# A change to a kernel

A Trainium2 kernel in raw Bass. Each change is traced through the code before it is run; then its result is given, and at the end why.

## The inputs

From the reference program:

~~~python
D_MODEL = 1024
BATCH = 1
SEQ = 512
DEPTH = 2
N_MIXERS = 2
RMS_EPS = 1e-6
L2_EPS = 1e-6
GDN_HEADS = 8
GDN_DK = 128
GDN_DV = 128
GDN_CONV = 4
GDN_CHUNK = 64
GDN_QK_WIDTH = GDN_HEADS * GDN_DK
GDN_V_WIDTH = GDN_HEADS * GDN_DV
GDN_IN_WIDTH = 2 * GDN_QK_WIDTH + 2 * GDN_V_WIDTH + 2 * GDN_HEADS
DIL_GROUPS = ((128, 1), (512, 4), (2048, 16))
N_DIL_GROUPS = 3
DIL_HEADS_PER_GROUP = 8
DIL_HEAD_DIM = 64
DIL_TOTAL_HEADS = N_DIL_GROUPS * DIL_HEADS_PER_GROUP
DIL_IN_WIDTH = 3 * DIL_TOTAL_HEADS * DIL_HEAD_DIM
DIL_OUT_WIDTH = DIL_HEADS_PER_GROUP * DIL_HEAD_DIM
ALIBI_MAX_BIAS = 8.0
FFN_HIDDEN = -(-8 * D_MODEL // (3 * 256)) * 256
GRID_W = 64
CTX_LEN = 256
HEAD_DIM = 64
NA_HEADS = 6
NA_WIN_R = 8
NA_WIN_C = 16
SG_GROUPS = 4
SG_CHUNK = 128
GQA_Q_HEADS = 6
GQA_KV_HEADS = 2
Q_BLOCK = 128
ROPE_THETA = 10000.0
D_A = NA_HEADS * HEAD_DIM
D_B = SG_GROUPS * HEAD_DIM
D_C = GQA_Q_HEADS * HEAD_DIM
D_MIX = D_A + D_B + D_C
D_KV_C = GQA_KV_HEADS * HEAD_DIM
N_MOD = 6
def setup_inputs(seed=0):
    out = dict(first_inputs(seed))
    for name, value in second_inputs(seed + 1).items():
        if name != "x":
            out[name + "_2"] = value
    return out
def setup_inputs(seed=0):
    import zlib
    import numpy as np
    out = dict(_drawn_inputs(seed))
    spreads = {}
    factors = {'norm_mix': 4.924,
     'norm_ffn': 4.906,
     'gdn_norm_w': 8.0,
     'dil_q_norm': 8.0,
     'dil_k_norm': 8.0,
     'b_mod_2': 3.411,
     'rpb_2': 40.598,
     'b_s_2': 31.312,
     'g_sgu_2': 31.084,
     'g_q_2': 8.0,
     'g_k_2': 8.0,
     'g_out_2': 8.0}
    for name, (base, spread) in spreads.items():
        noise = np.random.default_rng([zlib.crc32(name.encode()), seed]).standard_normal(out[name].shape)
        drawn = base * np.exp(spread * noise) if base else spread * noise
        out[name] = jnp.asarray(drawn.astype(out[name].dtype))
    for name, factor in factors.items():
        out[name] = (out[name] * factor).astype(out[name].dtype)
    return out
~~~

## The kernel

This version passes the check below. Parts that the changes do not touch are left out, as marked.

~~~python
from contextlib import ExitStack
from functools import partial
import numpy as np
import concourse.bass as bass
from concourse import mybir
F32 = mybir.dt.float32
F32R = mybir.dt.float32r
ALU = mybir.AluOpType
ACT = mybir.ActivationFunctionType
AX = mybir.AxisListType.X
M, A_, SUB = ALU.mult, ALU.add, ALU.subtract
S, LC, D = 512, 256, 1024
# ... lines 13 to 19 left out
C_NMIX, C_NFFN, C_GNW, C_CONV, C_DQ, C_DK, C_ALOG, C_DT = 0, 16, 32, 33, 129, 130, 131, 132
C_C, C_BMOD, C_GQ, C_GK, C_GOUT, C_LN, C_BS = 133, 149, 245, 247, 249, 265, 329
NCOL = 337
K_ID, K_ONE, K_BONE, K_EPS, K_SEL, K_SUM, K_RES = 0, 128, 256, 384, 389, 391, 398
# ... lines 24 to 30 left out
def constants():
# ... lines 32 to 60 left out
    for query, key in ((0, 0), (16, 8), (48, 32)):
        c, cc = query + i % 16, key + np.arange(256)[None, :] % 32
# ... lines 63 to 89 left out
    def at(self, *name):
        if self.counting and name not in self.stands:
            return None, 0
        return self.stands[name]
# ... lines 94 to 96 left out
    def done(self, *name):
        self.n += 16
        self.book.stands[name] = (self.sem, self.n)
        return self.sem, 16
# ... lines 101 to 107 left out
    def done(self, *name):
        self.n += 1
        self.book.note(name, self.sem, self.n)
        return self.sem, 1
    def mark(self, *name):
        self.book.note(name, self.sem, self.n)
    def wait_ge(self, sem, n):
        if n and self.seen.get(id(sem), 0) < n:
            self.seen[id(sem)] = n
            self.e.wait_ge(sem, n)
# ... lines 118 to 133 left out
        before, self.held[s] = self.held[s], name
        self.slot[name] = s
        return self.tiles[s], before
    def of(self, *name):
        return self.tiles[self.slot.get(name, 0)]
class Piece:
    def __init__(self, tag, n, load, col, kt, width, streams, final, evac, tok=False, fourth=False):
        self.tag, self.n, self.load, self.col, self.kt, self.width = tag, n, load, col, kt, width
# ... lines 142 to 156 left out
        self.key, self.hi, self.lo, self.n = key, hi, lo, n
# ... lines 158 to 205 left out
    def __init__(self, tag, streams, ready, scale, shift, gain=None, key=None, h=None, hi=None, lo=None):
        self.tag, self.streams, self.ready, self.scale, self.shift = tag, streams, ready, scale, shift
        self.gain, self.key, self.h, self.hi, self.lo = gain, key, h, hi, lo
# ... lines 209 to 212 left out
def build(nc, a, out):
    ctx = ExitStack()
    with ctx:
        def sb(name, shape):
            return ctx.enter_context(nc.sbuf_tensor(name, shape, F32))
        def sem(name):
            return ctx.enter_context(nc.semaphore(name))
# ... lines 220 to 225 left out
        X = sb("X", [128, 8, S])
        KC = sb("KC", [128, K_RES])
# ... lines 228 to 237 left out
        H = U[:, 0:4096].rearrange("p (a b) -> p a b", a=8)
# ... lines 239 to 244 left out
        e1, e64, ea2, one1, e128 = (KC[:, K_EPS + n:K_EPS + n + 1] for n in range(5))
        def col(n):
            return COL[:, n:n + 1]
# ... lines 248 to 257 left out
        at = book.at
# ... lines 259 to 266 left out
        PS = Ring(banks)
# ... lines 268 to 276 left out
        def bank(*name):
            ps, before = PS.take(*name)
            if before:
                pe.wait_ge(*at("ps", *before))
            return ps
# ... lines 282 to 293 left out
        def tp(outs):
            for o, i in outs:
                k = i.shape[0]
                x = pe.e.transpose(o, i, ident[0:k, 0:k])
            return x
        def activate(o, i, fn, **kw):
            if fn in (ACT.Exp, ACT.Ln) and act.table != "log":
                act.e.preload_act_table_set("natural_log_exp_and_others")
                act.table = "log"
            elif fn in (ACT.Silu, ACT.Gelu_apprx_tanh, ACT.Sigmoid):
                act.table = "other"
            return act.e.activation(o, i, fn, **kw)
        def act_square(src, n, *name):
# ... lines 307 to 309 left out
            activate(q[:, 0:n], src, ACT.Square).then_inc(*act.done("square", *name))
# ... lines 311 to 320 left out
        def act_rstd(n, scale, eps, *name):
            rr, before = RR.take(*name)
            act.wait_ge(*at("sum", *name))
            if before:
                act.wait_ge(*at("rr read", *before))
            activate(rr[:, 0:n], PS.of(*name)[:, 0:n], ACT.Ln, scale=scale, bias=eps).then_inc(*act.done("ps", *name))
            act.wait_ge(*at("ps", *name))
            activate(rr[:, 0:n], rr[:, 0:n], ACT.Exp, scale=-0.5).then_inc(*act.done("rstd", *name))
        def act_parts(key, hi, src, ks, ready):
            for k in ks:
                act.wait_ge(*at(*ready, k))
                activate(hi[:, k, :], src[:, k, :], ACT.Copy).then_inc(*act.done("x hi", key, k))
# ... lines 333 to 336 left out
        def dve_part(key, hi, lo, src, k):
            dve.wait_ge(*at("x hi", key, k))
            dve.e.tensor_tensor(lo[:, k, :], src[:, k, :], hi[:, k, :], SUB).then_inc(*dve.done("x lo", key, k))
        def dve_parts(key, hi, lo, src, kt):
            for k in range(kt):
                dve_part(key, hi, lo, src, k)
        def dve_rms_parts(tag, w, key, hi, lo, src):
            dve.wait_ge(*at("rstd", tag))
            for k in range(9):
                if k < 8:
                    dve.e.scalar_tensor_tensor(src[:, k, :], X[:, k, :], col(w + k), RR.of(tag)[:, 0:S], M, M).then_inc(
# ... lines 348 to 355 left out
        def columns(tag, c0, c1, kt, streams, evac):
            out_ = []
            for c in range(c0, c1, 512):
                w = min(512, c1 - c)
                out_ += [Piece(tag, (c - c0) // 128 + j, (tag, (c - c0) // 512), j, kt, 128, streams,
                               j == w // 128 - 1, evac) for j in range(w // 128)]
            return out_
# ... lines 363 to 383 left out
        def pe_products(pieces, wh, lead=1, between={}):
            for p in pieces:
                WH_OF[p.tag] = wh
            head = pieces[:lead]
            last = [s for s, x in enumerate(head[0].streams) if x][0]
            for what, p, n, s in steps(pieces, lead):
                if what == "evac":
                    if p.evac.pe:
                        p.evac.pe(n, s, PS.of(*product_name(p, n, s)), product_name(p, n, s))
                    continue
                if what == "split":
                    continue
                if p.tok:
                    pe_token_products(p, view(wh_of(p)[:, 0:int(np.prod(p.shape()))], p.shape()),
                                      p.pick(ring_lo[WSLOT.of(p.load)]))
                    pe_read(p)
                    continue
                early = lead > 1 and p in head
                group = [p] if not early else head if p is head[-1] else []
                for g in group:
                    bank(*product_name(g, g.n, s))
                    if early:
                        PS.keep(*product_name(g, g.n, s))
                    pe.wait_ge(*at("w lo", g.tag, g.n))
                for k in range(p.kt):
                    for g in group:
                        t = pe_tile(g, s, PS.of(*product_name(g, g.n, s)), k)
                        if k == p.kt - 1:
# ... lines 412 to 417 stand in the diff
                    if s == (last if early else g.ends_on()):
                        pe_read(g)
        def pe_read(p):
            pe.mark("wh read", p.tag, p.n)
            if p.final:
                pe.mark("ring read", p.load)
        def pe_token_products(p, hi, lo):
# ... lines 425 to 445 left out
        def act_split(p, wh):
            t, before = wh.take(p.tag, p.n)
            hi = view(t[:, 0:int(np.prod(p.shape()))], p.shape())
            act.wait_ge(*at("filled", p.load))
            if before:
                act.wait_ge(*at("wh read", *before))
            activate(hi, p.pick(ring[WSLOT.of(p.load)]), ACT.Copy).then_inc(*act.done("w hi", p.tag, p.n))
        def dve_split(p, wh):
            i = WSLOT.of(p.load)
            hi = view(wh.of(p.tag, p.n)[:, 0:int(np.prod(p.shape()))], p.shape())
            dve.wait_ge(*at("w hi", p.tag, p.n))
            dve.e.tensor_tensor(p.pick(ring_lo[i]), p.pick(ring[i]), hi, SUB).then_inc(*dve.done("w lo", p.tag, p.n))
        def act_products(pieces, wh, ahead=0, lead=1, taken=(), behind={}):
            for what, p, n, s in steps(pieces, lead):
                if what == "split" and p not in pieces[:ahead]:
                    act_split(p, wh)
                    if pieces.index(p) in behind:
                        behind[pieces.index(p)]()
                elif what == "evac" and p.evac.act and (p.tag, n, s) not in taken:
                    p.evac.act(n, s, PS.of(*product_name(p, n, s)), product_name(p, n, s))
        def dve_products(pieces, wh, ahead=0, lead=1):
            for what, p, n, s in steps(pieces, lead):
                if what == "split" and p not in pieces[:ahead]:
                    dve_split(p, wh)
                elif what == "evac" and p.evac.dve:
                    p.evac.dve(n, s, PS.of(*product_name(p, n, s)), product_name(p, n, s))
# ... lines 472 to 479 left out
            dve.e.tensor_tensor(X[:, n, :], X[:, n, :], ps, A_).then_inc(*dve.done("ps", *name))
# ... lines 481 to 527 left out
        def act_ffn_w_in(tag, c, ps=(0, 1)):
            for p in ps:
# ... lines 530 to 532 left out
                activate(WI[p][0], ffn_in_half(tag, c, p, ring), ACT.Copy).then_inc(*act.done("wi hi", tag, c, p))
        def dve_ffn_w_in(tag, c, ps=(0, 1), final=True):
            for p in ps:
                dve.wait_ge(*at("wi hi", tag, c, p))
                dve.e.tensor_tensor(WI[p][1], ffn_in_half(tag, c, p, ring), WI[p][0], SUB).then_inc(
# ... lines 538 to 540 left out
        def act_ffn_w_out(tag, c):
            act.wait_ge(*at("filled", (tag, "out", c // 2)))
            if c == 10:
                act.wait_ge(*at("gate up", tag, 10))
            elif c:
                act.wait_ge(*at("down", tag, c - 1))
            activate(WO(c)[0], ffn_out_half(tag, c, ring), ACT.Copy).then_inc(*act.done("wo hi", tag, c))
        def dve_ffn_w_out(tag, c):
            dve.wait_ge(*at("wo hi", tag, c))
            dve.e.tensor_tensor(WO(c)[1], ffn_out_half(tag, c, ring), WO(c)[0], SUB).then_inc(*dve.done("wo lo", tag, c))
# ... lines 551 to 557 left out
        def pe_ffn(tag, ns, then=None, mid={}, between={}, last=None):
# ... lines 559 to 639 left out
        def dve_ffn_gate(tag, ns, c, j, s):
# ... lines 641 to 646 left out
            dve.e.tensor_tensor(g[:, 0:n], SQ.of("gate", *name)[:, 0:n], PS.of("ffn", *name, 1)[:, 0:n], M).then_inc(
# ... lines 648 to 651 left out
            dve.e.tensor_tensor(lo, g[:, 0:n], hi, SUB).then_inc(*dve.done("tg read", *name))
# ... lines 653 to 659 left out
        def act_ffn(tag, ns, then=None, early=None, mid={}, taken=(), inner={}, outer={}):
# ... lines 661 to 685 left out
        def dve_ffn(tag, ns, take_out, then=None, early=None, mid={}, taken=(), last=None, inner={}):
# ... lines 687 to 723 left out
        def act_ffn1(tag, before, then=None, early=None, mid={}):
# ... lines 725 to 729 left out
        def pool_ffn1(tag, before, mid={}):
# ... lines 731 to 734 left out
        def pe_ffn1(tag, then=None, mid={}, last=None):
            pe_ffn(tag, [S], then, mid, {}, last)
        def dve_ffn1(tag, before, l, then=None, early=None, mid={}, last=None):
# ... lines 738 to 802 left out
        def dve_norm_weights(N, P):
            J = N.J
            if N.gain is not None:
                dve.wait_ge(*at("norm sums", N.tag))
                dve.e.reduce_sum(P.g5s, P.g5, AX).then_inc(*dve.done("norm sum", N.tag))
            dve.wait_ge(*at("norm weights", N.tag))
            for s in N.streams:
                dve.e.tensor_tensor(P.cbr[s][:, :, 2 * J:3 * J], P.cb[s][:, :, 0:J], P.cbr[s][:, :, 0:J], SUB).then_inc(
                    *dve.done("norm column", N.tag, s))
        def pe_norm_columns(N, P):
# ... lines 813 to 818 left out
            if N.gain is not None:
                ps = bank("consts", N.tag)
                pe.wait_ge(*at("norm sum", N.tag))
                pe.e.matmul(ps[:, 0:5], ones, P.g5s, start=True, stop=True).then_inc(*pe.done("consts", N.tag))
        def act_norm_columns(N, P):
            J = N.J
            for s in N.streams:
                for i in range(2):
                    act.wait_ge(*at("columns", N.tag, s, i))
                    activate(P.ct[s][0:3 * J, 512 * i:512 * i + 512], PS.of("columns", N.tag, s, i)[0:3 * J, :],
                             ACT.Copy).then_inc(*act.done("ps", "columns", N.tag, s, i))
        def dve_norm_consts(N):
# ... lines 831 to 838 left out
            dve.e.tensor_tensor(CS[:, 7:8], CS[:, 4:5], CS[:, 6:7], SUB).then_inc(*dve.done("consts there", N.tag))
# ... lines 840 to 858 left out
        def act_sums(N, s):
# ... lines 860 to 864 left out
            activate(rr[:, 0:n], PS.of("stat", N.tag, s)[:, 0:n], ACT.Copy).then_inc(*act.done("ps", "stat", N.tag, s))
# ... lines 866 to 876 left out
        def norm_rows(eng, N, s, part):
# ... lines 878 to 887 left out
            def parts(i, j):
# ... lines 889 to 891 left out
                eng.e.tensor_tensor(RWR[s][:, :, j:2 * j], v, RWR[s][:, :, 0:j], SUB).then_inc(
# ... lines 893 to 1063 left out
        def pe_attention(tag, steps_, side, ready):
            for nm in ready:
                pe.wait_ge(*at(*nm))
            for n in range(len(steps_) + 3):
# ... lines 1068 to 1089 left out
                if n >= 3:
                    m = n - 3
                    ps = bank(tag, m, "value")
                    for e, job in enumerate(steps_[m]):
                        vals = job[1]
# ... lines 1095 to 1180 left out
        def sp_mod(l, c):
            fill_cols(("mod", l, c), a["w_mod"][l][:, c * 512:(c + 1) * 512], 8, 512)
# ... lines 1183 to 1225 left out
        GC, BT, EG, KB, GL, TL, CD = (arena(o_ + 32 * n, 4, 8) for n in range(7))
# ... lines 1227 to 1307 left out
        def pe_gates_turned():
            ps, pb = bank("gates turned"), bank("beta turned")
# ... lines 1310 to 1316 left out
        def dve_gates_turned():
            ps, pb = PS.of("gates turned"), PS.of("beta turned")
# ... lines 1319 to 1343 left out
        def qkv_pieces(hg):
            out_ = []
# ... lines 1346 to 1407 left out
        def pe_heads(hg, i):
# ... lines 1409 to 1412 left out
            if 5 <= i <= 8:
# ... lines 1414 to 1417 left out
                pg, pb = bank("g row", hg, h), bank("beta row", hg, h)
# ... lines 1419 to 1641 left out
        def act_gdn(hg):
# ... lines 1643 to 1650 left out
            for c in range(4):
                act.wait_ge(*at("k turned", hg, c))
                for h in range(4):
                    activate(hs4(kbe[:, c, :], h), hs4(PS.of("k turned", hg, c), h), ACT.Copy,
                             scale=KB[:, c, h0 + h:h0 + h + 1]).then_inc(*act.done("k beta decayed", hg, c, h))
# ... lines 1656 to 1768 left out
        QD, KD, VD = arena(0, 12, 512), arena(6144, 12, 512), arena(12288, 4, 1536)
# ... lines 1770 to 1803 left out
        def dil_pieces():
            out_ = columns("dil q", 0, 1536, 8, [h_dil], head_norm(QD, col(C_DQ), 1.0, e64))
# ... lines 1806 to 1918 left out
                dve.e.tensor_copy(ROWS_[0:8, :], ps[0:8, :]).then_inc(*dve.done("ps", "dil meet", z, 0))
# ... lines 1920 to 1923 left out
                dve.e.tensor_copy(SB_[z], p2).then_inc(*dve.done("ps", "dil meet", z, 1))
# ... lines 1925 to 1941 left out
                dve.e.tensor_copy(ROWS_[0:4, :], ps[0:4, :]).then_inc(*dve.done("ps", "dil meet", z, 2))
# ... lines 1943 to 1947 left out
        def act_dil_meet(z):
            act.wait_ge(*at("dil d", z, 1))
            activate(SC_[z], SC_[z], ACT.Exp).then_inc(*act.done("dil e", z))
# ... lines 1951 to 2011 left out
        def act_dil_bias(h):
            act.wait_ge(*at("di"))
            for g, (o0, o1) in enumerate(((0, 256), (256, 384), (384, 512))):
                slope = float(2.0 ** (-8.0 * (g * 8 + h + 1) / 24))
                activate(BI[h % 4][:, o0:o1], DI[:, o0:o1], ACT.Copy, scale=slope).then_inc(
# ... lines 2017 to 2070 left out
        def act_dil_out():
            for p in dil_out_pieces()[0:2]:
                act_split(p, WHDO)
            for j in range(4):
                act.wait_ge(*at("dil o", j))
                activate(f_hi[:, j, :], PS.of("dil o", j), ACT.Copy).then_inc(*act.done("x hi", "o dil", j))
            act_products(dil_out_pieces(), WHDO, 2, 2)
        def dve_dil_out():
            for p in dil_out_pieces()[0:2]:
                dve_split(p, WHDO)
            for j in range(4):
                dve.wait_ge(*at("x hi", "o dil", j))
                dve.e.tensor_tensor(f_lo[:, j, :], PS.of("dil o", j), f_hi[:, j, :], SUB).then_inc(
# ... lines 2084 to 2086 left out
        XC = view(U[:, UN - 2048:UN], (8, LC))
        HC = view(U[:, UN - 4096:UN - 2048], (8, LC))
# ... lines 2089 to 2095 left out
        QA, QAX, KA, KAX = take(3, S), take(3, LC), take(3, S), take(3, LC)
        VA, VAX = take(4, 384), take(2, 384)
        ZB, ZBX = take(4, 512), take(2, 512)
        QC, QCX, KCx, KCX = take(3, S), take(3, LC), take(1, S), take(1, LC)
        VC, VCX = take(4, 128), take(2, 128)
# ... lines 2101 to 2112 left out
        STS, SG, SCR = take(6, 24), take(24), take(384)
        assert spare + 4096 + 2048 + 3072 <= 4096 + AMAX
        MASK, CO, SI, RM = NM[:, 0:768], NM[:, 768:1280], NM[:, 1280:1792], NM[:, 1792:1920]
        HP = [[view(ru(o, 8 * n), (8, n)) for o in (hi, lo)]
              for hi, lo, n in ((spare, 0, S), (spare + 4096, UN - 4096, LC))]
        XS, HS, NS2 = [X, XC], [H, HC], [S, LC]
        OT = H[:, :, :].rearrange("p a b -> p (a b)").rearrange("p (a b) -> p a b", a=4)
        OTX = HC.rearrange("p a b -> p (a b)").rearrange("p (a b) -> p a b", a=2)
        OTS = [OT, OTX]
        MGv = [part_views(4096, 20480, 8, S), part_views(8192, 10240, 8, LC)]
        WHM, WHO = [wh_ring(spare + 6144, i) for i in ((0, 1, 2), (2, 1, 0))], [wh_ring(24576) for _ in range(2)]
# ... lines 2124 to 2138 left out
        def gated(l, g, ready, N, then={}):
            def on_dve(n, s, ps, name):
# ... lines 2141 to 2143 left out
                dve.e.scalar_tensor_tensor(x, ps[:, 0:NS2[s]], MODS[l][:, 8 * g + n, s:s + 1], x, M, A_).then_inc(
# ... lines 2145 to 2152 left out
        def streams(l):
            out_ = [Stream((("ln mix", l), s), rows_of(HP[s][0], 8), rows_of(HP[s][1], 8), NS2[s]) for s in range(2)]
            return out_, (out_ if l == 0 else out_[:1])
        def store(dsts, scale=1.0):
            def on_act(n, s, ps, name):
                act.wait_ge(*at(*name))
                activate(dsts[s][:, n, :], ps[:, 0:dsts[s].shape[2]], ACT.Copy, scale=scale).then_inc(
                    *act.done("ps", *name))
            return Evac(act=on_act)
        def store_queries(n, s, ps, name):
# ... lines 2163 to 2165 left out
            activate(QA[:, n, :].rearrange("p (j r c) -> p j r c", j=4, r=8),
                     ps.rearrange("p (r j c) -> p j r c", r=8, j=4), ACT.Copy, scale=0.125).then_inc(
# ... lines 2168 to 2174 left out
        def turned(l):
# ... lines 2176 to 2188 left out
            def on_dve(n, s, ps, name):
                dst, w = place(n, s), NS2[s]
                rr = RR.of("head", name)[:, 0:w]
                dve.wait_ge(*at("rstd", "head", name))
                dve.e.scalar_tensor_tensor(dst, ps[:, 0:w], col((C_GQ if n < 3 else C_GK) + l), rr, M, M).then_inc(
# ... lines 2194 to 2204 left out
        def in_pieces(l):
            both, qs = streams(l)
            out_ = columns(("ka", l), 0, 384, 8, both, store((KA, KAX)))
# ... lines 2208 to 2241 left out
        def act_ctx_mid():
            N = N_IN[0]
            def load():
                act.wait_ge(*at("end", "dil out", "pe"))
                act.e.dma_start(XC, a["ctx"]).then_inc(*lane("xc").done("xc in"))
            def squares():
                act_norm_columns(N, P_FFN)
                act.wait_ge(*at("xc in"))
                for k in range(8):
                    activate(HC[:, k, :], XC[:, k, :], ACT.Square).then_inc(*act.done("square", N.tag, 1, k))
# ... lines 2252 to 2359 left out
        def act_in(l):
# ... lines 2361 to 2394 left out
            act_products(in_pieces(l), WHM[l], 3, 3, taken, {4 + k: partial(act_y, N, 0, k) for k in range(8 * l)})
            act.mark("end", ("in", l), "act")
        def dve_in(l):
# ... lines 2398 to 2403 left out
            dve_products(in_pieces(l), WHM[l], 3, 3)
# ... lines 2405 to 2417 left out
        def mix_outs(l):
            return [(0, t) for t in range(4)] + ([(1, t) for t in range(2)] if l == 0 else [])
# ... lines 2420 to 2422 left out
        def sp_values(l):
            for t in range(4):
                sp.wait_ge(*at("ps", "product", ("va", l), t, 0))
            if l:
                sp.wait_ge(*at("end", ("mix", 0), "pe"))
            for j in range(4):
                for r in range(8):
                    p0 = 64 * (r % 2) + KEY_COLUMN[j]
                    sp.e.dma_start(VW[32 * (r % 4):32 * (r % 4) + 32, 2 * j + r // 4, :],
                                   VA[p0:p0 + 32, r // 2, :]).then_inc(*lane("vw").done("vw", l))
# ... lines 2433 to 2438 stand in the diff
                for j in range(4):
                    jobs = []
                    for e, h in enumerate((2 * a, 2 * a + 1)):
                        pb, hv = slice(64 * e, 64 * e + 64), slice(h * 64, (h + 1) * 64)
                        qv = QA[pb, a, 128 * j:128 * j + 128]
                        kv = columns_of(KA[pb, a, :], KEY_COLUMN[j], 32)
                        jobs.append(([([(qv, kv, 0), (qv, KAX[pb, a, :], 256)], 512, local_bias(h, j))],
                                     [VW[:, 2 * j + i, hv] for i in range(2)] + [VAX[:, i, hv] for i in range(2)],
                                     OT[:, j, hv], ("bias", "mix", l, h)))
                    out_.append(jobs)
                if l == 0:
                    for t in range(2):
                        jobs = []
                        for e, h in enumerate((2 * a, 2 * a + 1)):
                            pb, hv = slice(64 * e, 64 * e + 64), slice(h * 64, (h + 1) * 64)
                            jobs.append(([([(QAX[pb, a, t * 128:(t + 1) * 128], KAX[pb, a, :], 0)], 256, None)],
# ... lines 2455 to 2476 stand in the diff
        def pool_bias(l):
            pool.e.memset(EZ, 0.0).then_inc(*pool.done("bias zero", l))
            for h in range(6):
                pool.wait_ge(*at("rpb", l, h))
                pool.wait_ge(*at("nm", l))
                pool.e.tensor_tensor(EB[h % 4], EB[h % 4], MASK, A_).then_inc(*pool.done("bias", "mix", l, h))
        def gate_tiles(l, i):
            s, t = mix_outs(l)[i]
            zb = (ZB, ZBX)[s]
            return STS[:, i, :], zb[:, t, 0:256], zb[:, t, 256:512], OTS[s][:, t, 384:640]
        def dve_gating(l, i, part):
# ... lines 2488 to 2492 left out
            elif part == 1:
                dve.wait_ge(*at("gate rstd", l, i))
                dve.e.tensor_scalar(vv, vv, st[:, 16:17], st[:, 18:19], SUB, M).then_inc(*dve.done("gate norm", l, i))
                dve.wait_ge(*at("gate norm", l, i))
                dve.wait_ge(*at("gs", l))
                dve.e.tensor_tensor(vv, vv, GS, M).then_inc(*dve.done("gate v", l, i))
            else:
                dve.wait_ge(*at("gate mix", l, i))
                for g in range(4):
                    dve.e.scalar_tensor_tensor(o[:, g * 64:(g + 1) * 64],
                                               PS.of("gate mix", l, i)[:, g * 64:(g + 1) * 64],
                                               col(C_BS + 4 * l + g), u[:, g * 64:(g + 1) * 64], A_, M).then_inc(
                        *dve.done("gate out", l, i, g))
                dve.mark("ps", "gate mix", l, i)
        def act_gating(l, i, part):
            st, u, vv, o = gate_tiles(l, i)
            if part == 0:
                act.wait_ge(*at("bn all", l, i))
                activate(st[:, 18:19], st[:, 17:18], ACT.Ln, bias=e1).then_inc(*act.done("gate ln", l, i))
                act.wait_ge(*at("gate ln", l, i))
                activate(st[:, 18:19], st[:, 18:19], ACT.Exp, scale=-0.5).then_inc(*act.done("gate rstd", l, i))
        def pe_gating(l, i, part):
            st, u, vv, o = gate_tiles(l, i)
            if part == 2:
                ps = bank("gate mix", l, i)
                pe.wait_ge(*at("gate v", l, i))
                pe.wait_ge(*at("ws", l))
                for g in range(4):
# ... lines 2521 to 2527 stand in the diff
            cc = SG[:, c0:c0 + len(outs)]
            act.wait_ge(*ready)
            for n, (s, t) in enumerate(outs):
                if n:
                    act.wait_ge(*at("group sum", l, i, n - 1))
                activate(SCR[:, 0:hi - lo], OTS[s][:, t, lo:hi], ACT.Square, accum_out=cc[:, n:n + 1]).then_inc(
                    *act.done("group sum", l, i, n))
            act.wait_ge(*at("group sum", l, i, len(outs) - 1))
            activate(cc, cc, ACT.Ln, scale=1.0 / (hi - lo), bias=e1).then_inc(*act.done("group ln", l, i))
            act.wait_ge(*at("group ln", l, i))
            activate(cc, cc, ACT.Exp, scale=-0.5).then_inc(*act.done("group rstd", l, i))
        def dve_group(l, i):
            lo, hi, c0 = GROUPS[i]
            dve.wait_ge(*at("group rstd", l, i))
            for n, (s, t) in enumerate(mix_outs(l)):
                dve.e.tensor_scalar(OTS[s][:, t, lo:hi], OTS[s][:, t, lo:hi], SG[:, c0 + n:c0 + n + 1], None, M
# ... lines 2544 to 2550 stand in the diff
                pe.wait_ge(*at("group out", l, group_of(k)))
                if s == 0 and k < 3:
                    for t in range(4):
                        x = pe.e.transpose(columns_of(ps, 16 * t, 16), OT[:, t, k * 128:(k + 1) * 128], ident)
                else:
                    x = tp([(ps[:, t * 128:(t + 1) * 128], OTS[s][:, t, k * 128:(k + 1) * 128])
                            for t in range(NS2[s] // 128)])
                x.then_inc(*pe.done("back", l, k, s))
        def act_back(l, k):
            for s in range(2 - l):
                act.wait_ge(*at("back", l, k, s))
# ... lines 2562 to 2567 stand in the diff
            n1 = local + 3
            gate = {2 + 3 * i + part: (i, part) for i in range(len(mix_outs(l))) for part in range(3)}
# ... lines 2570 to 2575 stand in the diff
                sp_bias(l, h)
            steps_, third, n1, gate, back = side_steps(l)
            for n in range(len(steps_)):
                if n == third:
                    sp.wait_ge(*at("step", ("mix", l), n - 1))
# ... lines 2581 to 2593 stand in the diff
                if n in gate:
# ... lines 2595 to 2609 stand in the diff
            def side(n):
                if n in gate:
                    act_gating(l, *gate[n])
                if n == n1:
                    act_group(l, 1, at("step", tag, n - 1))
                if n == n1 + 1:
# ... lines 2616 to 2627 stand in the diff
            def side(n):
                if n in gate:
                    dve_gating(l, *gate[n])
                if n == n1 + 1:
                    dve_group(l, 1)
                if n == n1 + 2:
                    dve_group(l, 2)
                if l == 0:
# ... lines 2636 to 2644 stand in the diff
        def o_pieces(l, pe_then={}, act_then={}, dve_then={}):
            N, P, ready = N_POST[l], P_O, ("y", ("ln mix", 1)) if l else ("alpha x",)
            def on_pe(n, s, ps, name):
                if s and n % 2:
                    pe_stat(N, P, s, n // 2)
                if s == 0 and n in (2, 4, 6):
                    pe_stat(N, P, s, n // 2 - 1)
                if s == 0 and n in pe_then:
                    pe_then[n]()
            def on_act(n, s, ps, name):
                act_z_square(N, s, n)
                if s == 0 and n in act_then:
                    act_then[n]()
            evac = Evac(pe=on_pe, act=on_act, dve=gated(l, 2, ready, N, dve_then))
            x = columns(("w o", l), 0, 1024, 8, merge_streams(l)[:1], evac)
# ... lines 2660 to 2676 stand in the diff
            def early():
                if l == 0:
                    act_sums(N, 1)
                act_norm_columns(N, P_O)
            then = {0: early, 4: lambda: act_ffn_w_in(tag, 0, [1]), 5: lambda: act_ffn_w_in(tag, 0, [0])}
            if l == 0:
# ... lines 2683 to 2708 stand in the diff
                    dve_tile(N, 1, i)
            def first():
                dve_norm_consts(N)
# ... lines 2712 to 2718 stand in the diff
            def ranks(k0):
                for k in range(k0, k0 + 4):
                    pe_rank(N, P_O, 1, k)
            def third():
                ranks(4)
                PS.release("spread", N.tag, 1)
            then = {0: lambda: pe_norm_columns(N, P_O)}
# ... lines 2726 to 2732 stand in the diff
            def second():
                pe_sums(N, 0)
            def fourth_():
                for i in range(3):
                    pe_rank(N, P_O, 0, i)
            def tile(k):
                if k < 5:
                    pe_rank(N, P_O, 0, k + 3)
# ... lines 2741 to 2743 left out
            between = {"tile": tile}
            if l == 0:
                between["last"] = lambda: pe_norm_columns(N_IN[1], P_FFN)
                between.update({1: lambda: pe_stat(N, P_O, 0, 3), (1, 3): second, 3: lambda: (pe_spread(N, 0), fourth_())})
            else:
                between[0] = lambda: (pe_stat(N, P_O, 0, 3), second(), pe_spread(N, 0), fourth_())
            mid = {} if l == 0 else {8: lambda: pe_norm_columns(N_END, P_FFN)}
            pe_ffn(tag, ns, None, mid, between, pe_in_last(1) if l == 0 else pe_end_last)
        def act_ffn2(l):
            N, tag, ns = N_POST[l], ("ffn2", l), NS2[:2 - l]
# ... lines 2754 to 2780 left out
        def dve_ffn2(l):
            N, tag, ns = N_POST[l], ("ffn2", l), NS2[:2 - l]
# ... lines 2783 to 2806 left out
                dve.e.scalar_tensor_tensor(x, ps, MODS[l][:, 40 + m, s:s + 1], x, M, A_).then_inc(*dve.done("ps", *name))
# ... lines 2808 to 2810 left out
        def pool_ffn2(l):
# ... lines 2812 to 2828 left out
            if l == 0:
                pool.wait_ge(*at("gate up", tag, 10))
# ... lines 2831 to 2845 left out
        def act_end():
# ... lines 2847 to 2852 left out
            for k in range(8):
                act.wait_ge(*at("rank", N_END.tag, 0, k))
                activate(X[:, k, :], PS.of("rank", N_END.tag, 0, k)[:, 0:S], ACT.Copy).then_inc(
# ... lines 2856 to 2986 left out
def layout(i):
    f = np.float32
    A = {k: np.ascontiguousarray(v) for k, v in i.items()}
# ... lines 2990 to 3011 left out
    cc = np.stack([feat(A["c_2"][0]), feat(A["c_ctx_2"])], axis=2)
# ... lines 3013 to 3042 left out
~~~

## The check

Each version is built for the chip and then run in the instruction-level simulator with its race detector on. The run must end, and the outputs must be finite and agree with the reference within bounds. A version can fail by a data race, a semaphore race, a deadlock, NaN or inf, wrong values, a read of memory that it has not written, or a refusal by the build. The simulator fills memory that was never written with NaN and refuses most reads of bytes that still belong to an earlier tile.

## Change 1, to the kernel above

~~~diff
--- before.py
+++ after.py
@@ -412,6 +412,8 @@
                             t.then_inc(*pe.done(*product_name(g, g.n, s)))
                     if early and group and s in between:
                         between[s](k)
+                if (p.tag, p.n) in between:
+                    between[p.tag, p.n]()
                 for g in group:
                     if early:
                         PS.release(*product_name(g, g.n, s))
@@ -2433,6 +2435,8 @@
         def local_bias(h, j):
             x = eb + 768 * (h % 4) + 256 * (0, 1, 1, 2)[j]
             return U[:, x:x + 2 * (ez - x)].rearrange("p (a b) -> p a b", a=2)[:, :, 0:256]
+        def third_groups(l):
+            return ([[(1, 0), (1, 1)]] if l == 0 else []) + [[(0, t)] for t in range(4)]
         def mix_steps(l):
             out_ = []
             for a in range(3):
@@ -2455,22 +2459,19 @@
                                          [VAX[:, i, hv] for i in range(2)], OTX[:, t, hv], None))
                         out_.append(jobs)
             local = len(out_)
-            for tile in range(3):
-                for t in range(4):
+            for s, t in [x for group in third_groups(l) for x in group]:
+                for tile in range(3):
+                    jobs = []
                     for g in range(2):
                         pb, hv, h = slice(64 * g, 64 * g + 64), slice(g * 64, (g + 1) * 64), 3 * g + tile
-                        qv = QC[pb, tile, t * 128:(t + 1) * 128]
-                        out_.append([([([(qv, KCx[pb, 0, :], 0)], 512, None), ([(qv, KCX[pb, 0, :], 0)], 256, None)],
-                                      [VC[:, i, hv] for i in range(4)] + [VCX[:, i, hv] for i in range(2)],
-                                      OT[:, t, 640 + h * 64:704 + h * 64], None)])
-                if l == 0:
-                    for t in range(2):
-                        jobs = []
-                        for g in range(2):
-                            pb, hv, h = slice(64 * g, 64 * g + 64), slice(g * 64, (g + 1) * 64), 3 * g + tile
-                            jobs.append(([([(QCX[pb, tile, t * 128:(t + 1) * 128], KCX[pb, 0, :], 0)], 256, None)],
-                                         [VCX[:, i, hv] for i in range(2)], OTX[:, t, 640 + h * 64:704 + h * 64], None))
-                        out_.append(jobs)
+                        q = (QC, QCX)[s][pb, tile, t * 128:(t + 1) * 128]
+                        banks_ = [([(q, KCX[pb, 0, :], 0)], 256, None)]
+                        vals = [VCX[:, i, hv] for i in range(2)]
+                        if s == 0:
+                            banks_ = [([(q, KCx[pb, 0, :], 0)], 512, None)] + banks_
+                            vals = [VC[:, i, hv] for i in range(4)] + vals
+                        jobs.append((banks_, vals, OTS[s][:, t, 640 + h * 64:704 + h * 64], None))
+                    out_ += [jobs] if s else [[job] for job in jobs]
             return out_, local
         def sp_bias(l, h):
             sp.e.dma_start(EB[h % 4], a["rpb"][l, h]).then_inc(*lane(f"rpb{h % 4}").done("rpb", l, h))
@@ -2521,7 +2522,7 @@
                     t = pe.e.matmul(ps[:, g * 64:(g + 1) * 64], WS[:, g, :], vv[:, g * 64:(g + 1) * 64],
                                     start=True, stop=True)
                 t.then_inc(*pe.done("gate mix", l, i))
-        GROUPS = {1: (384, 640, 0), 2: (0, 384, 6), 3: (640, 1024, 12)}
+        GROUPS = {1: (384, 640, 0), 2: (0, 384, 6)}
         def act_group(l, i, ready):
             lo, hi, c0 = GROUPS[i]
             outs = mix_outs(l)
@@ -2544,7 +2545,7 @@
                                     ).then_inc(*dve.done("group out", l, i, n))
             dve.mark("group out", l, i)
         def group_of(k):
-            return 2 if k < 3 else 1 if k < 5 else 3
+            return 2 if k < 3 else 1
         def pe_back(l, k):
             for s in range(2 - l):
                 ps = bank("back", l, k, s)
@@ -2562,6 +2563,60 @@
                 activate(MGv[s][2][:, k, :], PS.of("back", l, k, s)[:, 0:NS2[s]], ACT.Copy,
                          scale=col(C_GOUT + 8 * l + k)).then_inc(*act.done("ps", "back", l, k, s))
                 act.mark("merged", l, s, k)
+        def third_end(l, g):
+            return mix_steps(l)[1] + 6 * g + 5
+        def third_cols(l, g):
+            outs, t = third_groups(l)[g], NS2[third_groups(l)[g][0][0]] // 128
+            return slice(12 + mix_outs(l).index(outs[0]), 12 + mix_outs(l).index(outs[-1]) + 1), slice(
+                outs[0][1] * 128, (outs[-1][1] + 1) * 128)
+        def act_third(l, g):
+            outs, cc = third_groups(l)[g], SG[:, third_cols(l, g)[0]]
+            act.wait_ge(*at("out", ("mix", l), third_end(l, g)))
+            for n, (s, t) in enumerate(outs):
+                if n:
+                    act.wait_ge(*at("third sum", l, g, n - 1))
+                activate(SCR, OTS[s][:, t, 640:1024], ACT.Square, accum_out=cc[:, n:n + 1]).then_inc(
+                    *act.done("third sum", l, g, n))
+            act.wait_ge(*at("third sum", l, g, len(outs) - 1))
+            activate(cc, cc, ACT.Ln, scale=1.0 / 384, bias=e1).then_inc(*act.done("third ln", l, g))
+            act.wait_ge(*at("third ln", l, g))
+            activate(cc, cc, ACT.Exp, scale=-0.5).then_inc(*act.done("third rstd", l, g))
+        def dve_third(l, g):
+            cc = SG[:, third_cols(l, g)[0]]
+            dve.wait_ge(*at("third rstd", l, g))
+            for n, (s, t) in enumerate(third_groups(l)[g]):
+                dve.e.tensor_scalar(OTS[s][:, t, 640:1024], OTS[s][:, t, 640:1024], cc[:, n:n + 1], None, M).then_inc(
+                    *dve.done("third out", l, g, n))
+        def pe_third(l, g):
+            for n, (s, t) in enumerate(third_groups(l)[g]):
+                ps = bank("third", l, g, n)
+                pe.wait_ge(*at("third out", l, g, n))
+                tp([(ps[:, i * 128:(i + 1) * 128], OTS[s][:, t, (5 + i) * 128:(6 + i) * 128]) for i in range(3)]).then_inc(
+                    *pe.done("third", l, g, n))
+        def act_third_out(l, g):
+            for n, (s, t) in enumerate(third_groups(l)[g]):
+                act.wait_ge(*at("third", l, g, n))
+                for i in range(3):
+                    activate(MGv[s][2][:, 5 + i, t * 128:(t + 1) * 128], PS.of("third", l, g, n)[:, i * 128:(i + 1) * 128],
+                             ACT.Copy, scale=col(C_GOUT + 8 * l + 5 + i)).then_inc(
+                        *act.done(*(("third merged", l, g, n, i) if i < 2 else ("ps", "third", l, g, n))))
+            act.mark("third merged", l, g)
+        def pool_third(l, g):
+            s, c = third_groups(l)[g][0][0], third_cols(l, g)[1]
+            pool.wait_ge(*at("third merged", l, g))
+            pool.e.tensor_copy(MGv[s][0][:, 5:8, c], MGv[s][2][:, 5:8, c]).then_inc(*pool.done("third hi", l, g))
+        def dve_third_low(l, g):
+            s, c = third_groups(l)[g][0][0], third_cols(l, g)[1]
+            dve.wait_ge(*at("third hi", l, g))
+            dve.e.tensor_tensor(MGv[s][1][:, 5:8, c], MGv[s][2][:, 5:8, c], MGv[s][0][:, 5:8, c], SUB).then_inc(
+                *dve.done("third lo", l, g))
+            if s or g == len(third_groups(l)) - 1:
+                for k in range(5, 8):
+                    dve.mark("x lo", ("merge", l, s), k)
+        def third_at(l, delay):
+            return {third_end(l, g) + delay: g for g in range(len(third_groups(l)) - 1)}
+        def last_third(l):
+            return len(third_groups(l)) - 1
         MODS_0, MODS_1 = mods_at(1), mods_at(3)
         def side_steps(l):
             steps_, local = mix_steps(l)
@@ -2570,6 +2625,9 @@
             back = {n1 + 4 + 2 * k: k for k in range(5)}
             return steps_, local // 3, n1, gate, back
         def sp_mix(l):
+            if l == 0:
+                for c in range(2):
+                    sp_mod(1, c)
             for e in ("pe", "dve", "act"):
                 sp.wait_ge(*at("end", ("in", l), e))
             for h in range(4):
@@ -2581,13 +2639,20 @@
                     sp_bias(l, 4)
                     sp_bias(l, 5)
                 if l == 0:
-                    for c in range(12):
-                        if MODS_1[c, 0] == n:
+                    for c in range(2, 12):
+                        if MODS_1[c - 2, 0] == n:
                             sp_mod(1, c)
         def pool_mix(l):
             for e in ("pe", "dve", "act"):
                 pool.wait_ge(*at("end", ("in", l), e))
             pool_bias(l)
+            for k in range(5):
+                for s in range(2 - l):
+                    pool.wait_ge(*at("merged", l, s, k))
+                    pool.e.tensor_copy(MGv[s][0][:, k, :], MGv[s][2][:, k, :]).then_inc(
+                        *pool.done("x hi", ("merge", l, s), k))
+            for g in range(len(third_groups(l))):
+                pool_third(l, g)
         def pe_mix(l):
             steps_, third, n1, gate, back = side_steps(l)
             def side(n):
@@ -2595,15 +2660,16 @@
                     pe_gating(l, *gate[n])
                 if n in back:
                     pe_back(l, back[n])
+                if n in third_:
+                    pe_third(l, third_[n])
                 if l == 0:
                     for c, half in MODS_1:
                         if MODS_1[c, half] == n:
                             pe_mod(1, c, half)
+            third_ = third_at(l, 6)
             pe.wait_ge(*at("vw", l))
             pe_attention(("mix", l), steps_, side, (("end", ("in", l), "act"), ("end", ("in", l), "dve")))
             pe.mark("end", ("mix", l), "pe")
-            for k in range(5, 8):
-                pe_back(l, k)
         def act_mix(l):
             steps_, third, n1, gate, back = side_steps(l)
             tag = ("mix", l)
@@ -2616,12 +2682,19 @@
                     act_group(l, 2, at("step", tag, n - 1))
                 if n in back:
                     act_back(l, back[n])
+                if n in third_:
+                    act_third(l, third_[n])
+                if n in third_back:
+                    act_third_out(l, third_back[n])
+                if n in splits:
+                    act_split(o_pieces(l)[splits[n]], WHO[l])
+            third_, third_back, splits = third_at(l, 4), third_at(l, 7), o_splits(l)
             act_attention(tag, steps_, side)
             act.mark("end", tag, "act")
+            act_third(l, last_third(l))
             act.wait_ge(*at("end", tag, "pe"))
-            act_group(l, 3, at("end", tag, "dve"))
-            for k in range(5, 8):
-                act_back(l, k)
+            act_split(o_pieces(l)[2], WHO[l])
+            act_third_out(l, last_third(l))
         def dve_mix(l):
             steps_, third, n1, gate, back = side_steps(l)
             tag = ("mix", l)
@@ -2636,9 +2709,21 @@
                     for c, half in MODS_1:
                         if MODS_1[c, half] == n:
                             dve_mod(1, c, half)
+                if n - 2 in back:
+                    for s in range(2 - l):
+                        dve_part(("merge", l, s), *MGv[s], back[n - 2])
+                if n in third_:
+                    dve_third(l, third_[n])
+                if n in low:
+                    dve_third_low(l, low[n])
+                if n in splits:
+                    dve_split(o_pieces(l)[splits[n]], WHO[l])
+            third_, low, splits = third_at(l, 5), third_at(l, 8), o_splits(l)
             dve_attention(tag, steps_, side)
             dve.mark("end", tag, "dve")
-            dve_group(l, 3)
+            dve_third(l, last_third(l))
+            dve_split(o_pieces(l)[2], WHO[l])
+            dve_third_low(l, last_third(l))
         def merge_streams(l):
             return [Stream(("merge", l, s), rows_of(MGv[s][0], 8), rows_of(MGv[s][1], 8), NS2[s])
                     for s in range(2 - l)]
@@ -2660,17 +2745,15 @@
             if l:
                 return x
             return columns(("w o", l, "ctx"), 0, 1024, 8, [None, merge_streams(l)[1]], evac) + x
+        def o_splits(l):
+            n = len(mix_steps(l)[0])
+            return {n - 2: 0, n: 1}
         def sp_o(l):
             if l == 0:
                 fill_columns(("w o", l, "ctx"), a["w_o"][l], 8)
             fill_columns(("w o", l), a["w_o"][l], 8)
         def act_o(l):
             N, tag = N_POST[l], ("ffn2", l)
-            for s in range(2 - l)[::-1]:
-                for k in range(1, 8, 2):
-                    act.wait_ge(*at("merged", l, s, k))
-                    activate(MGv[s][0][:, k, :], MGv[s][2][:, k, :], ACT.Copy).then_inc(
-                        *act.done("x hi", ("merge", l, s), k))
             def parts(k0, k1):
                 for k in range(k0, k1):
                     act_norm_part(N, 1, k)
@@ -2683,26 +2766,19 @@
                 then.update({1: lambda: (act_rows(N, 1, 0), act_rows(N, 1, 1)), 2: lambda: act_spread(N, P_O, 1),
                              4: lambda: (act_ffn_w_in(tag, 0, [1]), parts(0, 4)), 5: lambda: (parts(4, 8), act_ffn_w_in(tag, 0, [0])),
                              7: lambda: act_residual(N, 1)})
-            act_products(o_pieces(l, act_then=then), WHO[l])
+            act_products(o_pieces(l, act_then=then), WHO[l], 3, 1 + l)
             act.mark("end", ("o", l), "act")
         def pool_o(l):
             N = N_POST[l]
             pool.wait_ge(*at("end", ("mix", l), "pe"))
-            pool.wait_ge(*at("group rstd", l, 3))
+            pool.wait_ge(*at("third rstd", l, last_third(l)))
             pool_norm_weights(N, P_O)
-            for s in range(2 - l)[::-1]:
-                for k in range(0, 8, 2):
-                    pool.wait_ge(*at("merged", l, s, k))
-                    pool.e.tensor_copy(MGv[s][0][:, k, :], MGv[s][2][:, k, :]).then_inc(
-                        *pool.done("x hi", ("merge", l, s), k))
             if l == 0:
                 for part in range(3):
                     pool_rows(N, 1, part)
             pool.mark("end", ("o", l), "pool")
         def dve_o(l):
             N, tag = N_POST[l], ("ffn2", l)
-            for s in range(2 - l)[::-1]:
-                dve_parts(("merge", l, s), MGv[s][0], MGv[s][1], MGv[s][2], 8)
             dve_norm_weights(N, P_O)
             def tiles(i0, i1):
                 for i in range(i0, i1):
@@ -2712,7 +2788,7 @@
             then = {1: first, 4: lambda: dve_ffn_w_in(tag, 0, [1], False), 5: lambda: dve_ffn_w_in(tag, 0, [0])}
             if l == 0:
                 then.update({4: lambda: (dve_ffn_w_in(tag, 0, [1], False), tiles(0, 4)), 5: lambda: (tiles(4, 9), dve_ffn_w_in(tag, 0, [0]))})
-            dve_products(o_pieces(l, dve_then=then), WHO[l])
+            dve_products(o_pieces(l, dve_then=then), WHO[l], 3, 1 + l)
             dve.mark("end", ("o", l), "dve")
         def pe_o(l):
             N = N_POST[l]
@@ -2726,7 +2802,11 @@
             if l == 0:
                 then.update({0: lambda: (pe_sums(N, 1), pe_norm_columns(N, P_O)), 2: lambda: pe_spread(N, 1),
                              3: lambda: ranks(0), 4: third, 5: lambda: pe_residual(N, 1)})
-            pe_products(o_pieces(l, pe_then=then), WHO[l])
+            def third_(k):
+                if k == 1:
+                    pe_third(l, last_third(l))
+            pe_products(o_pieces(l, pe_then=then), WHO[l], 1 + l,
+                        {0: third_} if l else {(("w o", l, "ctx"), 0): lambda: pe_third(l, last_third(l))})
             pe.mark("end", ("o", l), "pe")
         def pe_ffn2(l):
             N, tag, ns = N_POST[l], ("ffn2", l), NS2[:2 - l]
~~~

### Trace

1. Hunks in order.
   - `pe_products`: new hook `(p.tag, p.n) in between`.
   - `third_groups`, `mix_steps`: third-part steps are reordered tile-major.
   - `GROUPS`, `group_of`: group 3 goes.
   - New third chain: SG columns 12 to 17, SCR, OT/OTX columns 640:1024, banks `("third", l, g, n)`, MGv rows 5:8.
   - `sp_mix`: mods 0 and 1 load early, the others two ahead.
   - `pool_mix`: x hi copies and `pool_third`.
   - `pe_mix`, `act_mix`, `dve_mix`: new side work, and three WHO splits ahead.
   - `act_o`, `pool_o`, `dve_o`, `pe_o`: old merge splits go; ahead 3, lead `1 + l`, new between dicts.

2. Step counts. For l=0, `local` is 3·(4+2) = 18. The ctx group appends 2·3 = 6 steps of two jobs, and each of four image tiles appends 3·2 = 6 steps of one job: 48 in all, as before (3·(8+2) = 30 on top of 18). `third_end(0, g)` = 23, 29, 35, 41, 47. For l=1 local is 12, total 36, ends 17, 23, 29, 35. Each end closes exactly its group. A single job keeps `pb` for g=0 or 1 and the same QC, KCx, VC and OT slices as the old loop.

3. Do all delayed steps run? Delays reach 41+8 = 49 for l=0 and 29+8 = 37 for l=1. `pe_attention` runs `range(len(steps_) + 3)`, to 50 and 38. PE needs only 47 and 35. Act needs 48 for `third_back` and for split 1, DVE needs 49. The Act and DVE loop bounds are left out, so this is not settled; DVE must at least evacuate the value of m = n-3, which suggests the same bound.

4. SG and SCR. `third_cols(0, 0)`: `mix_outs` index of (1,0) is 4 and of (1,1) is 5, so slice(16, 18). Tile t gives slice(12+t, 13+t). All are inside `take(24)` and disjoint from groups 1 (0..5) and 2 (6..11). SCR holds 384 and 1024-640 = 384. Each sum after the first waits for its predecessor, and the next group's first write follows a wait on the last sum. Closed.

5. Chain for g=0, l=0. Act at 27 waits `("out", ("mix", 0), 23)`, then sums, ln and exp. DVE at 28 waits `third rstd` and scales in place. PE at 29 waits `third out` and transposes three 128-column blocks, 384 fp32, within a 2 KiB bank. Act at 30 waits `third` and writes MGv[1][2] rows 5 to 7. The third activation of each tile carries `("ps", "third", l, g, n)`, which is what `bank` waits for, and `act.mark("third merged", l, g)` covers all earlier Act increments. Pool waits that mark and writes hi; DVE at 31 waits `third hi` and writes lo. Does the name `out` exist? The attention lines are left out. Its producer appears to be DVE, since the old code waited for `at("end", tag, "dve")`.

6. Who marks rows for PE? For k<5, Pool does `x hi` and `dve_part` does `x lo` at n-2 in `back`. For 5..7 only `x lo` is marked: ctx at g=0 (`s` true), image at the last g. DVE increments are in order, so the last mark covers the earlier tiles. `x hi` is unmarked for 5..7; `dve_part` is the visible reader and is called only for k<5. `pe_tile` is left out; lo follows hi through `third hi`, so a wait on lo alone orders both.

7. Memory of MGv written during the mix. MGv[0] uses 4096 and 20480, MGv[1] uses 8192 and 10240. Takes run QA 1536, QAX 768, KA 1536, KAX 768, VA 1536, VAX 768, ZB 2048, ZBX 1024, then QC. If they start at 4096, lo at 4096 to 8192 covers QA, QAX, KA, part of KAX; ctx lo to 10240 covers the rest of KAX and VA; ctx hi to 12288 covers VAX and part of ZB. QC begins at 14080, untouched. Is a local read still pending? Local values end at n=20, the first back is n=25, and Pool waits `merged`, which follows PE's `back` transpose issued after those matmuls; matmuls complete in program order by the Trainium skill's page on TensorE. ZB's last reader is DVE gating at 13, before `group out` which PE awaits. VA was read by the `vw` DMAs PE waited for. Ordered, given that base.

8. WHO at 24576 is now written from step 46 (34 for l=1) rather than after `end pe`. What lives there is in left-out lines. The bias tables are the visible U-resident candidates, read only by local steps that ended long before. Nothing printed contradicts it.

9. Could the splits deadlock? Act at 46 waits `("filled", w o ctx load 0)`. SP issues mods 2..11 at `MODS_1[c-2, 0]`, then leaves its loop for `sp_o`. That fill needs a ring slot read by an old mod, which PE reads at a side step independent of Act's step 46 unless the MODS_1 steps run past it; `mods_at` is left out. The early mods 0 and 1 need only slots read by the in-products, which wait for nothing from the mix. No cycle is visible.

10. End of the mix. Act: `act_third(last)`, wait `end pe`, split 2, then `act_third_out` waits PE. PE in `pe_o`, l=0: ctx piece 0 has streams [None, s1], its tiles need group 0's rows and `w lo` of piece 0, split at step 48; the hook runs once as only s=1 exists, then `pe_third(4)` needs `third out`, issued by DVE before split 2. l=1: lead 2, group [p0, p1], after k=1 `third_` runs `pe_third(3)`, before k=5 needs the rows; keys `0` and tuple never collide. Pool's `pool_third(last)` waits on Act and precedes `pool_norm_weights`; DVE waits for weights only after `dve_third_low(last)`. No cycle.

11. PSUM ring, l=0, n=29: back takes 2 banks and third 2. Act frees backs at 29 and thirds at 30. PE meets them again a ring later. The ring size is left out; no printed line makes Act side 30 depend on that later take.

12. Split ahead: `pieces[:3]` matches pieces 0, 1, 2 split in order on both engines, with names resolved by tag and n; the take happens once each. The removed group 3 has no remaining caller: `act_group` and `dve_group` are called with 1 and 2, and `pool_o` now waits `third rstd` of the last group.

13. No fault follows from printed lines. The riskiest new access is Pool's early hi copy; `pool.wait_ge(*at("merged", l, s, k))`, behind PE's in-order back transpose, closes it. Residual risk lies in WHO's address and the hidden loop bounds. The forecast is a pass.

Verdict before the run: it passes the check (chance of passing: 73 in 100).

### Result

The version deadlocked.

~~~text
DeadlockException: Deadlock detected!
simulate(): machine quiescent with 34 timeline(s) still parked — deadlock:
  core 0 I-20894: parked on SemWait { wait: SyncWait { sync_type: semaphore, id: 103, ant_name: Some("pool_result"), wait_mode: sem_ge_imm, wait_value: Some(192), wait_reg: None }, receive_overhead_ns: 7 }
  core 0 I-25373: parked on SemWait { wait: SyncWait { sync_type: semaphore, id: 101, ant_name: Some("dve_result"), wait_mode: sem_ge_imm, wait_value: Some(1443), wait_reg: None }, receive_overhead_ns: 8 }
[cut]
~~~

## Trying a fix

The message parks one timeline on `pool_result` 192 and another on `dve_result` 1443; the cut hides the rest. Likely the first is DVE waiting for `third hi` of group 0. `pool_mix` queues every `pool_third` behind the copies for `k` 0 to 4. For l=0 `back` is 25, 27, 29, 31, 33, so Pool waits for `merged` of row 4, made by Act at 33, while `dve_third_low` of group 0 runs at 31. DVE stops there, and attention likely cannot carry Act to 33 without DVE. For l=1 the same pair is 27 and 25. Pool must follow Act's order: group 0 leaves Act at 30 (24), after row 2 at 29 (23), before row 3. Moving the Pool call keeps the early low half.

~~~diff
--- before.py
+++ after.py
@@ -2652,5 +2652,7 @@
                     pool.e.tensor_copy(MGv[s][0][:, k, :], MGv[s][2][:, k, :]).then_inc(
                         *pool.done("x hi", ("merge", l, s), k))
-            for g in range(len(third_groups(l))):
+                if k == 2:
+                    pool_third(l, 0)
+            for g in range(1, len(third_groups(l))):
                 pool_third(l, g)
         def pe_mix(l):
~~~

DVE at 31 (25 for l=1) now needs only Act work up to step 30 (24), and its row 2 part still finds its copy ahead of group 0. Rows 3 and 4 follow, used by DVE at 33 and 35, and group 1 leaves Act at 36. The number of Pool increments is unchanged. A second fault may show once the mix passes: the WHO ring size, the ring loads behind the early splits and the overlays rest on left-out lines. Chance of passing: 80 in 100.

The patched version passed the check.

The pass confirms the cause: moving `pool_third(l, 0)` ahead of rows 3 and 4 ends the deadlock, though the patched version was not run on a chip. It cures the fault, keeps the early low half and shows no other place to mend. "Pool must follow Act's order" is too strong: the printed arithmetic puts only row 4, fed at 33 (27), after DVE's wait at 31 (25). Attention's dependence on DVE was a guess at left-out lines; the two runs bear it out only indirectly, and the cut message does not name the waits. "Needs only Act work up to step 30" holds for the printed waits on Pool; what attention itself needs at that step is left out.

## Why change 1 failed

The rule is each engine's program order, taken from the code: an instruction behind an unmet wait in the same queue does not start, however ready its own inputs are. Before the change the merge copies stood in `pool_o` and `act_o` and the low halves in `dve_o`, after the mix, so none of these Pool copies was awaited inside the step loop. On a chip the same waits are unsatisfiable; the Trainium skill's page on debugging hangs lists that as a cause of a kernel hang.

The trace in hindsight. Step 5 went wrong. It says "Pool waits that mark and writes hi; DVE at 31 waits `third hi`", and treats Pool as free to serve group 0 at about step 30. It never placed `pool_third` behind the five row copies in Pool's own queue. Step 6 even recorded that Pool does the rows k<5, and step 7 used the first `back` at 25, but neither carried `back` to its last entry and compared it with the first entry of `low`.

Step 9 searched for a cycle only through SP and the splits. Step 10 looked at Pool only at the end of the mix, where `pool_third(last)` precedes the norm weights, and so closed with "No cycle". It also misplaced a split: `{n - 2: 0, n: 1}` splits piece 0 at step 46 for l=0, and step 48 is piece 1; this slip has no part in the deadlock. Step 11 looked only at PSUM banks around 29 and 30. Step 13 rested on these. Its forecast of a pass is false, and so is its "Residual risk lies in WHO's address and the hidden loop bounds": the fault lay in Pool's printed queue, joined to the left-out attention lines.

To carry over. When a change gives a helper engine several jobs that other engines await inside a step loop, write that engine's queue in order with the step at which each wait can be met. A job awaited at step n must not stand behind one whose feed needs, directly or through other engines, the waiting engine to pass step n. A feed that comes only after n is the sign to check for this.
